# Start of the layer-1 key/value projection: engine assignment for the first panel's low half, with masks, decode scratch and the memory-key load rearranged

A Trainium2 kernel in raw Bass, reviewed for correctness before it was run.

## The reference

~~~python
import math
import jax, jax.numpy as jnp
from jax import lax
import numpy as np
D_MODEL = 1024
BATCH = 1
SEQ = 512
DEPTH = 2
DEC_BATCH = 8
DEC_SEQ = 1
PAST_LEN = 1024
PAGE_SIZE = 128
N_A = DEPTH // 2
HEAD_DIM = 64
MIX_WIDTH = D_MODEL
MEM_HEADS = 4
MEM_WIDTH = MEM_HEADS * HEAD_DIM
SEQ_WIDTH = MIX_WIDTH - MEM_WIDTH
SSM_GROUP = 16
SSM_GROUPS = SEQ_WIDTH // SSM_GROUP
SSM_STATE = 64
FOX_HEADS = SEQ_WIDTH // HEAD_DIM
N_MEM = 256
D_FF = (11 * D_MODEL) // 4
CONV_W = 3
Q_BLOCK = 128
EPS = 1e-6
NEG_INF = -1e30
EIG_CLIP = -1e-4
ATTN_SCALE = HEAD_DIM ** -0.5
kernel_name = 's5_fox_yoco_decoder_step'
F32 = jnp.float32
def rmsnorm(x, g):
    xf = x.astype(F32)
    y = xf * lax.rsqrt(jnp.mean(xf * xf, axis=-1, keepdims=True) + EPS)
    return y.astype(x.dtype) * g
def s5_discretize(lam_re, lam_im, log_dt, b_re, b_im):
    lr = jnp.minimum(lam_re.astype(F32), EIG_CLIP)
    li = lam_im.astype(F32)
    dt = jnp.exp(log_dt.astype(F32))[:, None]
    mag = jnp.exp(lr * dt)
    ar = mag * jnp.cos(li * dt)
    ai = mag * jnp.sin(li * dt)
    den = lr * lr + li * li
    nr = ar - 1.0
    fr = (nr * lr + ai * li) / den
    fi = (ai * lr - nr * li) / den
    br = b_re.astype(F32)
    bi = b_im.astype(F32)
    bbr = fr[..., None] * br - fi[..., None] * bi
    bbi = fr[..., None] * bi + fi[..., None] * br
    return ar, ai, bbr, bbi
def _ssm_combine(e1, e2):
    a1r, a1i, b1r, b1i = e1
    a2r, a2i, b2r, b2i = e2
    return (a2r * a1r - a2i * a1i, a2r * a1i + a2i * a1r,
            a2r * b1r - a2i * b1i + b2r, a2r * b1i + a2i * b1r + b2i)
def s5_mix(u, h0r, h0i, lam_re, lam_im, log_dt, b_re, b_im, c_re, c_im, d_skip, w_glu, b_glu):
    bsz, t, _ = u.shape
    ar, ai, bbr, bbi = s5_discretize(lam_re, lam_im, log_dt, b_re, b_im)
    uf = u.astype(F32).reshape(bsz, t, SSM_GROUPS, SSM_GROUP)
    bu_r = jnp.einsum('btgc,gpc->btgp', uf, bbr)
    bu_i = jnp.einsum('btgc,gpc->btgp', uf, bbi)
    a_r = jnp.broadcast_to(ar, (1, t) + ar.shape)
    a_i = jnp.broadcast_to(ai, (1, t) + ai.shape)
    pr, pim, hr, hi = lax.associative_scan(_ssm_combine, (a_r, a_i, bu_r, bu_i), axis=1)
    h0r = h0r.astype(F32)[:, None]
    h0i = h0i.astype(F32)[:, None]
    hr = hr + pr * h0r - pim * h0i
    hi = hi + pr * h0i + pim * h0r
    y = (jnp.einsum('btgp,gcp->btgc', hr, c_re.astype(F32))
         - jnp.einsum('btgp,gcp->btgc', hi, c_im.astype(F32)))
    y = y.reshape(bsz, t, SEQ_WIDTH) + d_skip.astype(F32) * u.astype(F32)
    y = jax.nn.gelu(y).astype(u.dtype)
    y = y * jax.nn.sigmoid(y @ w_glu + b_glu)
    return y, hr[:, -1], hi[:, -1]
def mem_kv(mem, g, w):
    kv = rmsnorm(mem, g) @ w
    k, v = jnp.split(kv, 2, axis=-1)
    shape = mem.shape[:2] + (MEM_HEADS, HEAD_DIM)
    return k.reshape(shape), v.reshape(shape)
def mem_attention(q, mk, mv):
    s = jnp.einsum('bthd,bmhd->bhtm', q, mk).astype(F32) * ATTN_SCALE
    p = jax.nn.softmax(s, axis=-1).astype(mv.dtype)
    return jnp.einsum('bhtm,bmhd->bthd', p, mv)
def shared_kv(s, g, w_kv, b_f):
    bsz, t, _ = s.shape
    z = rmsnorm(s, g) @ w_kv
    k = z[..., :SEQ_WIDTH].reshape(bsz, t, FOX_HEADS, HEAD_DIM)
    v = z[..., SEQ_WIDTH:2 * SEQ_WIDTH].reshape(bsz, t, FOX_HEADS, HEAD_DIM)
    logf = jax.nn.log_sigmoid(z[..., 2 * SEQ_WIDTH:].astype(F32) + b_f.astype(F32)).astype(s.dtype)
    return k, v, logf
def fox_block(q, k, v, cq, ck, qpos, kpos):
    s = jnp.einsum('bqhd,bkhd->bhqk', q, k).astype(F32) * ATTN_SCALE
    s = s + jnp.transpose(cq, (0, 2, 1))[..., None] - jnp.transpose(ck, (0, 2, 1))[:, :, None, :]
    mask = kpos[None, :] <= qpos[:, None]
    s = jnp.where(mask, s, NEG_INF)
    p = jax.nn.softmax(s, axis=-1).astype(v.dtype)
    return jnp.einsum('bhqk,bkhd->bqhd', p, v)
def fox_prompt(q, k, v, logf):
    bsz, t, h, dh = q.shape
    nb = t // Q_BLOCK
    c = jnp.cumsum(logf.astype(F32), axis=1)
    qb = q.reshape(bsz, nb, Q_BLOCK, h, dh).swapaxes(0, 1)
    cqb = c.reshape(bsz, nb, Q_BLOCK, h).swapaxes(0, 1)
    pos = jnp.arange(t, dtype=jnp.int32)
    posb = pos.reshape(nb, Q_BLOCK)
    out = lax.map(lambda blk: fox_block(blk[0], k, v, blk[1], c, blk[2], pos), (qb, cqb, posb))
    return out.swapaxes(0, 1).reshape(bsz, t, h, dh)
def fox_sample(q, k_new, v_new, logf_new, k_past, v_past, logf_past):
    k = jnp.concatenate([k_past, k_new.astype(k_past.dtype)], axis=1)
    v = jnp.concatenate([v_past, v_new.astype(v_past.dtype)], axis=1)
    logf = jnp.concatenate([logf_past.astype(F32), logf_new.astype(F32)], axis=1)
    c = jnp.cumsum(logf, axis=1)
    t_new = q.shape[1]
    total = k.shape[1]
    past = total - t_new
    kpos = jnp.arange(total, dtype=jnp.int32)
    return fox_block(q, k, v, c[:, past:], c, kpos[past:], kpos)
def causal_dwconv(u, prev, w, b):
    t = u.shape[1]
    ext = jnp.concatenate([prev.astype(u.dtype), u], axis=1)
    y = ext[:, 0:t] * w[0]
    for j in range(1, CONV_W):
        y = y + ext[:, j:j + t] * w[j]
    return y + b, ext[:, t:]
def conv_ffn(h, w_up, cw, cb, w_down, prev):
    u = h @ w_up
    y, new_prev = causal_dwconv(u, prev, cw, cb)
    g, val = jnp.split(y, 2, axis=-1)
    return (jax.nn.silu(g) * val) @ w_down, new_prev
def run_trunk(x, mem_ks, mem_vs, ssm_r0, ssm_i0, conv_prev, fox_attend, p):
    bsz, t, _ = x.shape
    new_r, new_i, new_conv = [], [], []
    kv_rows = None
    for l in range(DEPTH):
        if l == N_A:
            kv_rows = shared_kv(x, p['kv_norm'], p['w_kv'], p['b_f'])
        h = rmsnorm(x, p['norm_mix_pre'][l])
        z = h @ p['w_in'][l]
        z_seq = z[..., :SEQ_WIDTH]
        q_mem = z[..., SEQ_WIDTH:].reshape(bsz, t, MEM_HEADS, HEAD_DIM)
        if l < N_A:
            seq_out, hr, hi = s5_mix(z_seq, ssm_r0[l], ssm_i0[l], p['lam_re'][l], p['lam_im'][l],
                                     p['log_dt'][l], p['b_re'][l], p['b_im'][l], p['c_re'][l],
                                     p['c_im'][l], p['d_skip'][l], p['w_glu'][l], p['b_glu'][l])
            new_r.append(hr)
            new_i.append(hi)
        else:
            q = z_seq.reshape(bsz, t, FOX_HEADS, HEAD_DIM)
            seq_out = fox_attend(q, kv_rows[0], kv_rows[1], kv_rows[2]).reshape(bsz, t, SEQ_WIDTH)
        mem_out = mem_attention(q_mem, mem_ks[l], mem_vs[l]).reshape(bsz, t, MEM_WIDTH)
        o = jnp.concatenate([seq_out.astype(x.dtype), mem_out.astype(x.dtype)], axis=-1) @ p['w_out'][l]
        x = x + rmsnorm(o, p['norm_mix_post'][l])
        f, cp = conv_ffn(rmsnorm(x, p['norm_ffn_pre'][l]), p['w_up'][l], p['conv_w'][l],
                         p['conv_b'][l], p['w_down'][l], conv_prev[l])
        new_conv.append(cp)
        x = x + rmsnorm(f, p['norm_ffn_post'][l])
    return x, jnp.stack(new_r), jnp.stack(new_i), jnp.stack(new_conv), kv_rows
def setup_inputs(seed: int = 0) -> dict:
    key = jax.random.key(seed)
    ks = iter(jax.random.split(key, 48))
    def nrm(shape, scale):
        return jax.random.normal(next(ks), shape, F32) * scale
    n_pages = PAST_LEN // PAGE_SIZE
    n_used = DEC_BATCH * n_pages
    n_pool = n_used + max(1, n_used // 4)
    f2 = 2 * D_FF
    g, pp, cc = SSM_GROUPS, SSM_STATE, SSM_GROUP
    d = D_MODEL
    out = {}
    out['x_prompt'] = nrm((BATCH, SEQ, d), 1.0)
    out['x_sample'] = nrm((DEC_BATCH, DEC_SEQ, d), 1.0)
    out['state_ssm_re'] = nrm((N_A, DEC_BATCH, g, pp), 0.5)
    out['state_ssm_im'] = nrm((N_A, DEC_BATCH, g, pp), 0.5)
    out['cache_k'] = nrm((n_pool, PAGE_SIZE, FOX_HEADS, HEAD_DIM), 1.0)
    out['cache_v'] = nrm((n_pool, PAGE_SIZE, FOX_HEADS, HEAD_DIM), 1.0)
    out['cache_logf'] = jax.nn.log_sigmoid(nrm((n_pool, PAGE_SIZE, FOX_HEADS), 1.0) + 2.5)
    out['cache_mem_k'] = nrm((DEPTH, DEC_BATCH, N_MEM, MEM_HEADS, HEAD_DIM), 1.0)
    out['cache_mem_v'] = nrm((DEPTH, DEC_BATCH, N_MEM, MEM_HEADS, HEAD_DIM), 1.0)
    out['state_ffn_conv'] = nrm((DEPTH, DEC_BATCH, CONV_W - 1, f2), 1.0)
    out['page_table'] = jax.random.permutation(next(ks), n_pool)[:n_used].reshape(DEC_BATCH, n_pages).astype(jnp.int32)
    out['mem_prompt'] = nrm((BATCH, N_MEM, d), 1.0)
    out['w_in'] = nrm((DEPTH, d, MIX_WIDTH), d ** -0.5)
    out['w_out'] = nrm((DEPTH, MIX_WIDTH, d), MIX_WIDTH ** -0.5)
    out['norm_mix_pre'] = 1.0 + nrm((DEPTH, d), 0.05)
    out['norm_mix_post'] = 1.0 + nrm((DEPTH, d), 0.05)
    out['norm_ffn_pre'] = 1.0 + nrm((DEPTH, d), 0.05)
    out['norm_ffn_post'] = 1.0 + nrm((DEPTH, d), 0.05)
    out['mem_norm'] = 1.0 + nrm((DEPTH, d), 0.05)
    out['w_mem_kv'] = nrm((DEPTH, d, 2 * MEM_WIDTH), d ** -0.5)
    out['lam_re'] = -0.5 + nrm((N_A, g, pp), 0.01)
    out['lam_im'] = math.pi * jnp.arange(pp, dtype=F32) + nrm((N_A, g, pp), 0.01)
    out['log_dt'] = jax.random.uniform(next(ks), (N_A, g), F32, math.log(1e-3), math.log(1e-1))
    out['b_re'] = nrm((N_A, g, pp, cc), (2.0 * cc) ** -0.5)
    out['b_im'] = nrm((N_A, g, pp, cc), (2.0 * cc) ** -0.5)
    out['c_re'] = nrm((N_A, g, cc, pp), 0.5)
    out['c_im'] = nrm((N_A, g, cc, pp), 0.5)
    out['d_skip'] = nrm((N_A, SEQ_WIDTH), 0.5)
    out['w_glu'] = nrm((N_A, SEQ_WIDTH, SEQ_WIDTH), SEQ_WIDTH ** -0.5)
    out['b_glu'] = nrm((N_A, SEQ_WIDTH), 0.01)
    out['kv_norm'] = 1.0 + nrm((d,), 0.05)
    out['w_kv'] = nrm((d, 2 * SEQ_WIDTH + FOX_HEADS), d ** -0.5)
    out['b_f'] = jax.random.uniform(next(ks), (FOX_HEADS,), F32, 1.0, 4.0)
    out['w_up'] = nrm((DEPTH, d, f2), d ** -0.5)
    out['conv_w'] = nrm((DEPTH, CONV_W, f2), CONV_W ** -0.5)
    out['conv_b'] = nrm((DEPTH, f2), 0.01)
    out['w_down'] = nrm((DEPTH, D_FF, d), D_FF ** -0.5)
    return out
def reference(x_prompt, x_sample, state_ssm_re, state_ssm_im, cache_k, cache_v, cache_logf,
              cache_mem_k, cache_mem_v, state_ffn_conv, page_table, mem_prompt,
              w_in, w_out, norm_mix_pre, norm_mix_post, norm_ffn_pre, norm_ffn_post,
              mem_norm, w_mem_kv, lam_re, lam_im, log_dt, b_re, b_im, c_re, c_im, d_skip,
              w_glu, b_glu, kv_norm, w_kv, b_f, w_up, conv_w, conv_b, w_down):
    p = dict(w_in=w_in, w_out=w_out, norm_mix_pre=norm_mix_pre, norm_mix_post=norm_mix_post,
             norm_ffn_pre=norm_ffn_pre, norm_ffn_post=norm_ffn_post, lam_re=lam_re, lam_im=lam_im,
             log_dt=log_dt, b_re=b_re, b_im=b_im, c_re=c_re, c_im=c_im, d_skip=d_skip,
             w_glu=w_glu, b_glu=b_glu, kv_norm=kv_norm, w_kv=w_kv, b_f=b_f, w_up=w_up,
             conv_w=conv_w, conv_b=conv_b, w_down=w_down)
    bp = x_prompt.shape[0]
    mem_pairs = [mem_kv(mem_prompt, mem_norm[l], w_mem_kv[l]) for l in range(DEPTH)]
    p_mem_k = jnp.stack([m[0] for m in mem_pairs])
    p_mem_v = jnp.stack([m[1] for m in mem_pairs])
    zeros_ssm = jnp.zeros((N_A, bp, SSM_GROUPS, SSM_STATE), F32)
    zeros_conv = jnp.zeros((DEPTH, bp, CONV_W - 1, 2 * D_FF), x_prompt.dtype)
    y_prompt, p_ssm_re, p_ssm_im, p_conv, p_kv = run_trunk(
        x_prompt, p_mem_k, p_mem_v, zeros_ssm, zeros_ssm, zeros_conv, fox_prompt, p)
    p_k, p_v, p_logf = p_kv
    bs = x_sample.shape[0]
    k_past = cache_k[page_table].reshape(bs, -1, FOX_HEADS, HEAD_DIM)
    v_past = cache_v[page_table].reshape(bs, -1, FOX_HEADS, HEAD_DIM)
    logf_past = cache_logf[page_table].reshape(bs, -1, FOX_HEADS)
    def fox_attend_sample(q, k_new, v_new, logf_new):
        return fox_sample(q, k_new, v_new, logf_new, k_past, v_past, logf_past)
    y_sample, s_ssm_re, s_ssm_im, s_conv, s_kv = run_trunk(
        x_sample, cache_mem_k, cache_mem_v, state_ssm_re, state_ssm_im, state_ffn_conv,
        fox_attend_sample, p)
    s_k, s_v, s_logf = s_kv
    return (y_prompt, y_sample, p_ssm_re, p_ssm_im, p_k, p_v, p_logf, p_mem_k, p_mem_v, p_conv,
            s_ssm_re, s_ssm_im, s_k, s_v, s_logf, s_conv)
_drawn_inputs = setup_inputs
def setup_inputs(seed=0):
    import zlib
    import numpy as np
    out = dict(_drawn_inputs(seed))
    spreads = {}
    factors = {'lam_re': 4.14, 'b_glu': 8.0, 'conv_b': 4.861}
    for name, (base, spread) in spreads.items():
        noise = np.random.default_rng([zlib.crc32(name.encode()), seed]).standard_normal(out[name].shape)
        drawn = base * np.exp(spread * noise) if base else spread * noise
        out[name] = __import__('jax').numpy.asarray(drawn.astype(out[name].dtype))
    for name, factor in factors.items():
        out[name] = (out[name] * factor).astype(out[name].dtype)
    return out
~~~

## The kernel before

This version passed the check below.

Parts that the change does not touch are left out, as marked.

~~~python
import math
from contextlib import ExitStack
import numpy as np
import concourse.bass as bass
from concourse import mybir
F32 = mybir.dt.float32
F32R = mybir.dt.float32r
BF16 = mybir.dt.bfloat16
I32 = mybir.dt.int32
ALU = mybir.AluOpType
ACT = mybir.ActivationFunctionType
AX = mybir.AxisListType
P = 128
T = 512
NB = 8
NT = T + NB
HALF = ((0, 264), (264, NT))
D = 1024
KD = D // P
DFF = 2816
KF = DFF // P
KH = KF // 2
SEQW = 768
KS = SEQW // P
HEADS = 12
MEMH = 4
DH = 64
NMEM = 256
PAST = 1024
PAGE = 128
PAGES = PAST // PAGE
GROUPS, STATE, CH = 48, 64, 16
PAIRS = GROUPS // 2
CHUNK = 8
NCH = T // CHUNK
THIRDS = 3
TP = PAIRS // THIRDS
TG = GROUPS // THIRDS
EPS = 1e-6
NEG = -1e30
SCALE = DH ** -0.5
TWO_PI = 2 * math.pi
ROUND = 12582912.0
PI_LO = 3.1415925
class Own:
# ... lines 46 to 57 left out
    def sync(self):
        self.eng.wait_ge(*self.last)
def phases():
    out = [("win0", KD, 8), ("memkv0", KD, 4), ("memkv1", KD, 4), ("glu", KS, 6), ("wout0", KD, 8)]
# ... lines 62 to 74 left out
def misc_jobs():
# ... lines 76 to 88 left out
    for l in range(2):
        if l == 0:
            jobs += [("mmaxT", l), ("mmax", l), ("mden", l), ("mpv", l), ("mfin", l)]
        else:
            jobs += [("qrow", l, a) for a in range(2)] + [("q", b, a) for b in range(2) for a in range(2)]
            jobs += [("qrow", l, 2)]
            for m in range(12):
                jobs += [("kvtok", m), ("kvsamp", m)]
# ... lines 97 to 106 left out
TURNED_OUT = [(c, a) for cs in ((0, 1), (2, 3, 4)) for a in range(2) for c in cs]
# ... lines 108 to 111 left out
FOX_PAIRS = HEADS // 2
# ... lines 113 to 121 left out
BANKS = [score_banks(l) for l in range(2)]
NBANKS = [len(b) for b in BANKS]
LAST = [{p: n for n, (p, _) in enumerate(b)} for b in BANKS]
FIRST = [{p: n for n, (p, _) in reversed(list(enumerate(b)))} for b in BANKS]
STEPS = [n + 3 for n in NBANKS]
BANK0 = (0, NBANKS[0])
MK = 6
MK_EARLY = 4
AREAS = range(4, 10)
KV_PAGE, QB_PAGE = 10, 11
EXTRA = range(12, 16)
TURNED_PAGE = 16
LF_HEAD = 8
K_EARLY = 30
Q_PANEL = {2: 3, 3: 6, 4: 9}
Q_STEP = {5: 4, 6: 9, 7: 15}
LOGF_AT, DECAY_AT = 2, 4
SPLITS_KV = 6 * KD + 3 * KS
LAST_READ = 2
ROOT_1, HI_NEXT, ROOT_PRE, RECIP_PRE = 4, 5, 10, 13
K_FIRST = (2, 3)
K_BEFORE_LO = (3, 4, 6, 8, 10, 12, 14, 16, 18, 20, 22, 24)
K_BEHIND = K_BEFORE_LO[2:] + (26, 28)
HALF_B = NB // 2
SOFT_AT = (2, 22)
PV_AT = (10, 12, 14, 16, 18, 20, *range(22, 40))
PV_BESIDE = len(PV_AT) // 4
MQ_AT = {31: (0,), 32: (1, 2), 33: (3, 4), 34: (5, 6), 35: (7,)}
MS_AT = 36
V_BESIDE_K = K_EARLY + 12
def value_step(n):
    i = (n - NB * PAGES) // 2
    return PV_AT[i] if i < len(PV_AT) else STEPS[1] + (i - len(PV_AT)) // 3
def page_loads():
    early, ks, vs = (0, 1, 2, 3, KV_PAGE), (0, 1, 2, 3, AREAS[5], TURNED_PAGE), AREAS[0:5]
    out = [(n, early[n % 5]) for n in range(K_EARLY)]
    nk, nv = K_EARLY, 0
    while nk < NB * PAGES:
        if nk < V_BESIDE_K or (nk + nv) % 5 in (0, 2, 4):
            out.append((nk, ks[(nk - K_EARLY) % 6]))
            nk += 1
        else:
# ... lines 164 to 174 left out
PAGE_LOADS = page_loads()
PAGE_BUFFER = dict(PAGE_LOADS)
LOADED_AT = {n: i for i, (n, _) in enumerate(PAGE_LOADS)}
def pair_count(l, p):
    return p + MEMH // 2 if l else p - FOX_PAIRS
def stat_cols(units):
    u = sorted(2 * qi + e for e, qi, _, _ in units)
    return slice(u[0], u[-1] + 1, u[-1] - u[0] or 1)
def scores_read(n):
    last = SOFT_AT[1]
    return K_EARLY + min(n, last) * (NB * PAGES - K_EARLY) // last
def page_buffer(n):
    return PAGE_BUFFER[n]
# ... lines 188 to 206 left out
def program(nc, I, O):
    PH, PANELS = phases()
    J, FJ = misc_jobs(), fox_jobs()
    ctx = ExitStack()
    with ctx:
        def sb(name, shape, dt=F32):
            return ctx.enter_context(nc.sbuf_tensor(name, shape, dt))
# ... lines 214 to 334 left out
        a = Arena(tables_at, tables_end)
        mb = [dict(v=a("mv0", [P, NB, 2, NMEM]), prod=a("mprod0", [P, 2, NMEM]), s_flat=a("ms0", [P, 2 * NB * MEMH + 32]),
                   dst=a("mdst0", [P, 8, NB * MEMH]), mask=a("mem_mask0", [P, NMEM]), vm=a("mvm0", [P, 2, NMEM])[:])]
        late = [a(f"mk0_{n}", [P, 2, NMEM]) for n in range(MK_EARLY, MK)]
        a = Arena(bp_at, bp_end)
        mb[0]["k"] = [a(f"mk0_{n}", [P, 2, NMEM]) for n in range(MK_EARLY)] + late
        a = Arena(free, top)
        h_hi = a("h_hi", [P, KH, NT], F32R)
# ... lines 343 to 354 left out
        after_heads = a.at
        lf = nc.alloc_sbuf_tensor_at("lf", [HEADS, 3, NT], F32, offset=kh_at + 4 * T * LF_HEAD)
        vtok = y[:, 0:6, :].rearrange("p a b -> p (a b)").rearrange("p (c h d) -> p c h d", c=4, h=HEADS)
        kvs = a("kvs", [P, 2, SEQW])
        lfs = a("lfs", [NB, HEADS])
        qb = [a("qb0", [P, SEQW])]
        keep = a.at
        kvT = a("kvT", [P, NT])
        ktok = [a(f"ktok{s}", [P, 4, P]) for s in range(2)]
        lft = a("lft", [P, 4, HEADS])
        kv_page = a("kv_page", [P, SEQW])
        a = Arena(mem_kT_at + 4 * 2 * NMEM, mem_kT_at + 4 * 2 * 2 * NMEM + 4 * 2 * 512)
        logf_at = a.at
        logf = a("logf", [P, NB, PAGES, HEADS])
        qb.append(a("qb1", [P, SEQW]))
        a = Arena(keep, top)
        heads.append(dict(prob=[a(f"prob{s}", [P, T]) for s in range(2)],
                          probT=[a(f"probT{s}", [P, T]) for s in range(2)],
                          onorm=[nc.alloc_sbuf_tensor_at("onorm", [P, 4, 2, DH], F32, offset=logf_at)] * 2))
        kvq = nc.alloc_sbuf_tensor_at("kvq", [NB, SEQW // 2], F32, offset=newconv_at)
        mba = Arena(free, after_heads)
        mb1 = dict(v=mba("mv1", [P, NB, 2, NMEM]))
        mk1 = mba("mk1", [P, NB, 2, NMEM])
        mb1["k"] = [mk1[:, b] for b in range(NB)]
        extra = [mba(f"extra{n}", [P, SEQW]) for n in range(len(EXTRA))]
        mb1.update(prod=mba("mprod1", [P, 2, NMEM]), s_flat=mba("ms1", [P, 2 * NB * MEMH + 32]),
                   dst=mba("mdst1", [P, 8, NB * MEMH]), mask=a("mem_mask1", [P, NMEM]))
        mb1["vm"] = mb1["prod"][:]
        mb.append(mb1)
        for m_ in mb:
            m_["s"] = m_["s_flat"][:, 0:2 * NB * MEMH].rearrange("p (b c h) -> p b c h", c=2, h=MEMH)
        areas = nc.alloc_sbuf_tensor_at("areas", [P, 6, KH * P], F32, offset=weights_at)
        spare = nc.alloc_sbuf_tensor_at("spare", [P, SEQW], F32, offset=(convw_at + 4 * 4 * 2 * KF + 31) // 32 * 32)
        turned = nc.alloc_sbuf_tensor_at("turned", [P, SEQW], F32, offset=x_hi_at + 4 * 6 * NT)
        page = [areas[:, 2 * n:2 * n + 2, KD * P:KH * P] for n in range(3)]
        page += [t.rearrange("p (a d) -> p a d", a=2) for t in (
            spare[:], *(areas[:, n, 0:SEQW] for n in range(len(AREAS))), kv_page[:],
            qb[1][:], *(e_[:] for e_ in extra), turned[:])]
        a = Arena(stats_at + 4 * NT, stats_end + 4 * NMEM)
        sc_flat = a("sc", [P, 2, HALF_B * (PAGES + 1) * HEADS + 32 - HEADS])
        sc = [sc_flat[:, i, 0:HALF_B * (PAGES + 1) * HEADS].rearrange("p (b g h) -> p b g h", g=PAGES + 1, h=HEADS)
              for i in range(2)]
        pre = a("pre", [P, NB, PAGES, HEADS])
        pre_page = pre.rearrange("p b g h -> p (b g h)").rearrange("p (a d) -> p a d", a=2)
        fst = a("fst", [P, 6, NB * HEADS])
        lmask = fst[0:NB, 4, :].rearrange("r (b h) -> r b h", h=HEADS)
        block_diag = nc.alloc_sbuf_tensor_at("block_diag", [P, SEQW // 2], F32, offset=newconv_at)[:]
        vm = rstd[:, 0:SEQW // 2]
        z_dram = nc.dram_tensor("z_scratch", [SEQW, NT], F32, kind="Internal").ap()
        y_dram = nc.dram_tensor("y_scratch", [SEQW, NT], F32, kind="Internal").ap()
        assert nc.sbuf_base == nc_base
        big = [ctx.enter_context(nc.psum_tensor(f"big{n}", [P, 512], F32)) for n in range(4)]
        misc = [ctx.enter_context(nc.psum_tensor(f"misc{n}", [P, 512], F32)) for n in range(4)]
        def sem(name):
            return ctx.enter_context(nc.semaphore(name))
# ... lines 410 to 415 left out
        S = {}
# ... lines 417 to 447 left out
        OFF = dict(mix_pre=0, mix_post=16, ffn_pre=32, ffn_post=48, mem=64, kv=80, dskip=88, bglu=94)
# ... lines 449 to 453 left out
        def _(sp):
# ... lines 455 to 650 left out
            def page_load(n):
                before = page_before(n)
                b, late = page_buffer(n), n >= NB * PAGES and (before is None or before < NB * PAGES)
                if late and b == KV_PAGE:
                    sp.wait_ge(s_("dp_ready"), 3)
                elif late and b in (QB_PAGE, TURNED_PAGE):
                    sp.wait_ge(s_("k_used"), NB * PAGES)
                elif before is not None and before < NB * PAGES:
                    sp.wait_ge(s_("k_used"), before + 1)
                elif before is not None:
                    sp.wait_ge(s_("v_used"), before - NB * PAGES + 1)
# ... lines 662 to 664 left out
            def beside_win1(i):
                if i == 5:
                    sp.wait_ge(panel_done, PH["win1"][2] + 1)
                    for n in range(5):
                        page_load(n)
            loaded = [5]
            def beside_kv(i):
# ... lines 672 to 680 left out
                used = K_BEHIND[i - 4] if i >= 4 else K_FIRST[i // 2] if i else 0
                while loaded[0] < K_EARLY and (page_before(loaded[0]) or 0) < used:
                    page_load(loaded[0])
                    loaded[0] += 1
            weights("win1", cols(I["w_in"][1]), beside_win1)
            wf = I["w_kv"].rearrange("(k p) n -> p k n", p=P)
            weights("kvf", lambda i: wf[:, :, 2 * SEQW:2 * SEQW + HEADS])
            weights("kv", cols(I["w_kv"]), beside_kv)
            for n in range(loaded[0], K_EARLY):
                page_load(n)
            sp.wait_ge(panel_done, PH["kv"][2] + 12)
            ahead = [(O["prompt_v"][0, c * P:(c + 1) * P], vtok[:, c, :, 0:DH]) for c in range(4)]
            ahead += [(O[n].rearrange("b t h d -> (b t) (h d)"), kvs[0:NB, i, :]) for i, n in enumerate(("sample_k", "sample_v"))]
            last_area = max(n for n, b in PAGE_LOADS if b in AREAS)
            first_extra = min(n for n, b in PAGE_LOADS if b in EXTRA)
            for n, _ in PAGE_LOADS[K_EARLY:]:
                if n == first_extra:
                    sp.wait_ge(s_("s_done"), BANK0[1] + FIRST[1][FOX_PAIRS])
                    load(mk1[:].rearrange("p b c n -> p (b c) n"),
                         I["cache_mem_k"][1].rearrange("b (c p) h d -> p (b c) (h d)", p=P), "mk1_in")
                page_load(n)
                if K_EARLY + 6 <= n < K_EARLY + 12:
                    store(*ahead[n - K_EARLY - 6])
                elif n == 27 * NB * PAGES // 16:
                    mem_v(1, mb[1])
            sp.wait_ge(s_("v_used"), last_area + 1 - NB * PAGES)
            weights("wout1", cols(I["w_out"][1]))
            ffn_weights(1)
            for i, (c, a_) in enumerate(TURNED_OUT):
                sp.wait_ge(s_("ytok_ready"), i + 1)
                dst = O["y_prompt"][0, c * P:(c + 1) * P, :] if c < 4 else O["y_sample"].rearrange("b t d -> (b t) d")
                store(dst[:, 512 * a_:512 * a_ + 512], ytok[c][0:(P if c < 4 else NB), 512 * a_:512 * a_ + 512])
# ... lines 713 to 717 left out
        def _(pool):
# ... lines 719 to 733 left out
            own.tell(pool.affine_select(out=sel[:], in_=sel[:], compare_op=ALU.not_equal, fill=1.0, base=0,
                                        pattern=[[-1, NB], [0, P]], channel_multiplier=1), s_("consts"), 1)
            def lo(q, slot, kb):
                pool.wait_ge(hi_made, q + 1)
                pool.tensor_tensor(w_lo[slot][:, 0:kb, :], raw[slot][:, 0:kb, :],
# ... lines 739 to 749 left out
            def s5_tables():
# ... lines 751 to 786 left out
                for t in range(THIRDS):
                    doubling(32, slice(t * TP, t * TP + TP))
                    own.eng.sem_inc(s_("table_ready"), 1)
            def mem_mask(m):
                own.do(pool.memset(m["mask"][:], 0.0))
                own.sync()
# ... lines 793 to 798 left out
            def s5_beside():
# ... lines 800 to 841 left out
                own.sync()
                mem_mask(mb[0])
                kb, _, base, _ = PH["glu"]
                for i in range(2):
                    lo(base + i, (base + i) % 2, kb)
                add_z(THIRDS - 1)
            def k_products(first, stop):
                for n in range(first, stop):
                    b = n // PAGES
                    if n % PAGES == 0:
                        pool.wait_ge(s_("qb_ready"), b + 1)
                    pool.wait_ge(s_(page_in(n)[0]), page_in(n)[1])
                    p = page_at(n)
                    own.tell(pool.tensor_tensor(p, p, qb[b % 2][:].rearrange("p (a d) -> p a d", a=2), ALU.mult),
                             s_("k_product"), n + 1)
            def diagonal():
                pool.wait_ge(s_("k_used"), K_EARLY)
                own.do(pool.memset(block_diag, 0.0))
                own.sync()
                for q in range(4):
                    mask = block_diag[32 * q:32 * q + HEADS, :].rearrange("p (h d) -> p h d", d=DH)
                    own.do(pool.affine_select(out=mask, in_=mask, compare_op=ALU.not_equal, fill=1.0,
                                              base=-(HEADS // 2) * (q // 2),
                                              pattern=[[-1, HEADS // 2], [0, DH]], channel_multiplier=1))
                    own.sync()
                own.mark(s_("blocks_set"))
                mem_mask(mb[1])
            def head_zeros(i):
                if i in (3, 4):
                    pool.wait_ge(lo_made, PH["win1"][2] + i + 1)
                if i == 3:
                    for s in range(2):
                        pool.wait_ge(s_(f"crows_out{s}"), 32 * (6 - s))
                    own.tell(pool.memset(kh[DH:P, :, :], 0.0), s_("heads_set"), 1)
                    own.sync()
                elif i == 4:
                    own.tell(pool.memset(qh[DH:P, :, :], 1.0), s_("heads_set"), 2)
                    own.sync()
                elif i == 5:
                    own.tell(pool.memset(kvs[:], 0.0), s_("heads_set"), 3)
            for name, (kb, n, base, _) in PH.items():
                if name == "win1":
                    lo(base, base % 2, kb)
                    lo(base + 1, (base + 1) % 2, kb)
                    for i in range(2, n):
                        lo(base + i, (base + i) % 2, kb)
                        head_zeros(i)
                    continue
                if name == "kv":
                    for i in range(n):
                        if i == 1:
                            pool.wait_ge(s_("xlo_made"), SPLITS_KV)
                        k_products(K_BEFORE_LO[i - 1] if i else 0, K_BEFORE_LO[i])
                        lo(base + i, (base + i) % 2, kb)
                    k_products(K_BEFORE_LO[n - 1], K_EARLY + 2)
                    diagonal()
                    k_products(K_EARLY + 2, NB * PAGES)
                    continue
                if name == "win0":
                    s5_tables()
                    s5_beside()
                    continue
                if name in ("memkv0", "memkv1"):
                    continue
                first = 2 if name in ("glu", "up00", "up10") or n <= 2 else 0
                for i in range(min(first, n) if name != "glu" else 0):
                    lo(base + i, (base + i) % 2, kb)
                if n > first:
                    with pool.Fori(0, (n - first) // 2) as it:
                        for half in range(2):
                            lo(it * 2 + (base + first + half), (base + half) % 2, kb)
        @block.vector
        def _(dve):
            own = Own(dve, dve_step)
            do, tell, sync, mark = own.do, own.tell, own.sync, own.mark
            V = dve
# ... lines 918 to 921 left out
            def sum_step(m):
# ... lines 923 to 929 left out
                tell(ins, s_("sq_used"), stat[0] + 2)
            def lo(q):
                kb, slot = KD, q % 2
                dve.wait_ge(hi_made, q + 1)
# ... lines 934 to 976 left out
            LR, X1, TH, MAG, SN, CS, R8, FR, FI, T0, T1, T2, R1, R2, UR, UI = range(16)
            def cmul(o_r, o_i, a_r, a_i, b_r, b_i, t0, conj=False, neg_i=False):
                tt(o_r, a_r, b_r, ALU.mult)
                tt(t0, a_i, b_i, ALU.mult)
# ... lines 981 to 1012 left out
            def s5_factor():
                dve.wait_ge(s_("pole_ready"), 1)
                AR, AI = pw_r[:, :, 1], pw_i[:, :, 1]
# ... lines 1016 to 1072 left out
                do(V.tensor_tensor(gt, gt, time_order(y[:, m, :]), ALU.mult))
                do(V.tensor_tensor(gate[:, m, T:NT], gate[:, m, T:NT], y[:, m, T:NT], ALU.mult))
                mark(s_("gated"))
            def time_order(tile):
                return tile[:, 0:T].rearrange("p (j k) -> p k j", j=CHUNK)
            def mem_q():
                dve.wait_ge(s_("s5_zero"), 3)
                evac(("qrow", 0, 1), qrow[0:NB, SEQW:D], bank(("qrow", 0, 1))[0:NB, 256:512])
                sync()
                mark(s_("qrow_ready"))
            def mem_sample(l, m, b):
                if l:
                    dve.wait_ge(s_("mk1_in"), 16)
                else:
                    dve.wait_ge(s_(f"mkpage_in{b % MK}"), 16 * (b // MK + 1))
                full(dve, ("mq", l, b))
                q_b = bank(("mq", l, b))[:, 0:256].unsqueeze(1).to_broadcast([P, 2, 256])
                ins = V.tensor_tensor(m["prod"][:], m["k"][b if l else b % MK][:], q_b, ALU.mult)
                freed(own, ins, ("mq", l, b))
                sync()
                tell(V.tensor_reduce(m["s"][:, b], m["prod"][:].rearrange("p c (h d) -> p c h d", d=DH), AX.X,
                                     ALU.add), s_("mk_used"), NB * l + b + 1)
                sync()
            def mem_max(l, m):
                sv = m["s_flat"][:, 0:2 * NB * MEMH]
# ... lines 1098 to 1118 left out
            def decode_max(s, st, H, nb=NB):
                do(V.tensor_reduce(st[:, 0, 0:nb * H].rearrange("p (b h) -> p b h", h=H),
                                   s.rearrange("p b g h -> p b h g"), AX.X, ALU.max))
                sync()
                mark(s_("dmax1"))
            def decode_spread(st, H, jT, n, nb=NB):
                BH = nb * H
                mx, dg = st[:, 1, 0:BH], st[:, 2, 0:BH]
                full(dve, jT)
                freed(own, V.tensor_reduce(mx[0:BH, 0:1], bank(jT)[0:BH, 0:P], AX.X, ALU.max), jT)
                sync()
                tell(V.tensor_scalar(dg[0:BH, :], ident[0:BH, 0:BH], mx[0:BH, 0:1], None, ALU.mult, ALU.bypass),
# ... lines 1131 to 1207 left out
            def pre_norm(name, l):
                for k in range(KD):
                    split_lo(k, x[:, k, :], gain(name, k, l))
            def read_panel(q, dst_of, mult=True):
                slot = q % 2
                dve.wait_ge(panel_done, q + 1)
# ... lines 1214 to 1419 left out
            def ffn(l):
                for f in range(2):
                    _, n, base, _ = PH[f"up{l}{f}"]
                    step0, r = own.n, None
                    K = 10
# ... lines 1425 to 1484 left out
            BH = NB * HEADS
            def past_sums():
# ... lines 1487 to 1489 left out
                for pg in range(1, PAGES):
                    tt(pre[:, :, pg, :], pre[:, :, pg - 1, :], logf[:, :, pg - 1, :], ALU.add)
                tot = fst[:, 3, 0:BH].rearrange("p (b h) -> p b h", h=HEADS)
                tt(tot, pre[:, :, PAGES - 1, :], logf[:, :, PAGES - 1, :], ALU.add)
            def past_decay():
                evac(("dtot",), fst[:, 5, 0:BH], bank(("dtot",))[:, 0:BH])
                sync()
                past_decay_half(0)
            def past_decay_half(a_):
                cq = fst[:, 5, 0:BH].rearrange("p (b h) -> p b h", h=HEADS)
                full(dve, ("dc", a_))
                bs = slice(4 * a_, 4 * a_ + 4)
                src = bank(("dc", a_))[:, 0:384].rearrange("p (b g h) -> p b g h", b=4, h=HEADS)
                freed(own, V.tensor_tensor(pre[:, bs], cq[:, bs].unsqueeze(2).to_broadcast([P, 4, PAGES, HEADS]),
                                           src, ALU.subtract), ("dc", a_))
            def new_scores(part):
                snew, idneg = fst[0:NB, 0, 0:HEADS], fst[0:NB, 0, 16:16 + NB]
                own_page = sc_flat[0:NB, :, 0:HALF_B * (PAGES + 1) * HEADS].rearrange(
                    "r i (b g h) -> r i b g h", g=PAGES + 1, h=HEADS)[:, :, :, PAGES, :]
                of_all = [NB, 2, HALF_B, HEADS]
                if part < 2:
                    tt(kvq[:], kvs[0:NB, 0, 384 * part:384 * part + 384], qrow[0:NB, 384 * part:384 * part + 384],
                       ALU.mult)
                    do(V.tensor_reduce(snew[:, 6 * part:6 * part + 6], kvq[:].rearrange("p (h d) -> p h d", d=DH), AX.X,
                                       ALU.add))
                elif part == 2:
                    do(V.memset(sc_flat[:, :, HALF_B * (PAGES + 1) * HEADS:], 0.0))
                    for i in range(2):
                        do(V.memset(sc[i][:, :, PAGES, :], NEG))
                    do(V.tensor_scalar(idneg, ident[0:NB, 0:NB], -NEG, NEG, ALU.mult, ALU.add))
                    ts(snew, snew, SCALE, None, ALU.mult, ALU.bypass)
                else:
                    idb, neg = (t_.rearrange("r (i b) -> r i b", i=2).unsqueeze(3).to_broadcast(of_all)
                                for t_ in (ident[0:NB, 0:NB], idneg))
                    tt(own_page, idb, snew.unsqueeze(1).unsqueeze(1).to_broadcast(of_all), ALU.mult)
                    tt(own_page, own_page, neg, ALU.add)
                sync()
            done = [0]
            def k_scores(upto):
                for n in range(done[0], upto):
                    dve.wait_ge(s_("k_product"), n + 1)
                    b = n // PAGES
                    tell(V.tensor_reduce(sc[b // HALF_B][:, b % HALF_B, n % PAGES, :].rearrange("p (a h) -> p a h", a=2),
                                         page_at(n).rearrange("p a (h d) -> p a h d", d=DH), AX.X, ALU.add),
                         s_("k_used"), n + 1)
                done[0] = upto
            for m in range(8):
                q = PH["win1"][2] + m
                slot = q % 2
                dve.wait_ge(panel_done, q + 1)
# ... lines 1540 to 1554 left out
                elif m == 5:
                    sync()
                    mark(s_("q1_ready"))
                elif m == 6:
                    evac(("qrow", 1, 0), qrow[0:NB, 0:512], bank(("qrow", 1, 0))[0:NB, :])
                    evac(("qrow", 1, 1), qrow[0:NB, 512:SEQW], bank(("qrow", 1, 1))[0:NB, 0:256])
                    sync()
                    mark(s_("qrow_ready"))
                    k_scores(K_FIRST[0])
            sync()
            mark(s_("q1_ready"))
            pre_norm("kv", 0)
            k_scores(K_FIRST[1])
            q = PH["kvf"][2]
            dve.wait_ge(panel_done, q + 1)
            z_, m_, l_ = lf[:, 0, :], lf[:, 1, :], lf[:, 2, :]
            do(V.tensor_tensor(z_[:, 0:264], big[2 * (q % 2)][0:HEADS, 0:264], rstd[0:HEADS, 0:264], ALU.mult))
            tell(V.tensor_tensor(z_[:, 264:NT], big[2 * (q % 2) + 1][0:HEADS, 0:256], rstd[0:HEADS, 264:NT], ALU.mult),
                 panel_read, q + 1)
            sync()
            dve.wait_ge(s_("bf_in"), 16)
            ts(z_, z_, bf[:, 0:1], None, ALU.add, ALU.bypass)
            tell(V.scalar_tensor_tensor(m_, z_, -1.0, z_, ALU.mult, ALU.min), s_("nabs_ready"), 1)
            def log_forget():
                dve.wait_ge(s_("log_made"), 1)
# ... lines 1580 to 1582 left out
            def decay_row():
                do(V.tensor_tensor_scan(z_[:, 0:T], l_[:, 0:T], m_[:, 0:T], 0.0, ALU.mult, ALU.subtract))
                sync()
                mark(s_("c_ready"))
                evac(("qrow", 1, 2), qrow[0:NB, SEQW:D], bank(("qrow", 1, 2))[0:NB, 0:256])
                sync()
                mark(s_("qrow_ready"))
            dve.wait_ge(s_("heads_set"), 3)
            def kv_out(m):
# ... lines 1592 to 1599 left out
                mark(s_("ktok_ready" if m < 6 else "vtok_ready"))
                evac(("kvsamp", m), kvs[0:NB, m // 6, (m % 6) * P:(m % 6 + 1) * P], bank(("kvsamp", m))[0:NB, 0:P])
                if m == LOGF_AT:
                    full(dve, ("logf",))
# ... lines 1604 to 1710 left out
        def _(act):
            own = Own(act, act_step)
            do, tell, sync, mark = own.do, own.tell, own.sync, own.mark
            A = act
            stat = [0, 0, 0]
            def hi(kb, half_c, it=None):
                slot = half_c % 2
                if it is None:
                    q, loads = half_c, half_c // 2 + 1
                else:
                    q, loads = it * 2 + half_c, it + (half_c // 2 + 1)
                act.wait_ge(raw_loaded[slot], loads * 16)
                if it is not None or q >= 2:
                    act.wait_ge(panel_done, q - 1)
                A.activation(w_hi[slot][:, 0:kb, :], raw[slot][:, 0:kb, :], ACT.Copy).then_inc(hi_made, 1)
            def run(name, work=None, ahead=True, started=True):
                kb, n, base, nxt = PH[name]
                work = work or (lambda it, half: None)
                if not started:
                    hi(kb, base)
                    hi(kb, base + 1)
                pairs = n // 2
                if pairs > 2:
                    with act.Fori(0, pairs - 1) as it:
                        for half in range(2):
                            hi(kb, base + half + 2, it)
                            work(it, half)
                for i in range(n - 2 if pairs > 2 else 0, n):
                    if i + 2 < n:
                        hi(kb, base + i + 2)
                    elif ahead:
                        hi(PH[nxt][0], base + i + 2)
                    work(i // 2, i % 2)
            def root_half(name, n):
                if stat[2] >= 2:
                    act.wait_ge(s_("rstd_ready"), 3 if stat[2] == 3 else stat[2] - 1)
                stat[2] += 1
                job, (c0, c1) = ("ms", name, n), HALF[n]
                full(act, job)
                freed(own, A.activation(sd[:, c0:c1], bank(job)[:, 0:c1 - c0], ACT.Sqrt, bias=eps[:, 0:1]), job)
            def root_halves(name):
                for n in range(2):
                    root_half(name, n)
# ... lines 1754 to 1763 left out
            def mem_hi(l, ks):
                for k in ks:
                    tell(A.activation(mem_x[l]["hi"][:, k, :], memT[:, k, :], ACT.Copy, scale=gain("mem", k, l)),
                         s_("mem_hi_made"), KD * l + k + 1)
            def c_copy(t):
# ... lines 1769 to 1969 left out
            def square_half(ph, m, n):
# ... lines 1971 to 1975 left out
                A.activation(sq[:, m % 2, c], y[:, m, c], ACT.Square).then_inc(s_("sq_last"), 1)
            def run_to_norm(ph, name, started=True):
                kb, n, base, nxt = PH[ph]
                n0 = stat[0]
# ... lines 1980 to 2015 left out
            def ffn(l):
                for f in range(2):
                    base = PH[f"up{l}{f}"][2]
                    done = 22 * l + 11 * f
                    def work(it, half):
                        fb = it + (f * KH + half * KF)
                        uu, yy = uc[half], yc[half]
# ... lines 2023 to 2030 left out
                        if half == 1:
                            act.wait_ge(s_("conv_made"), it * 2 + (2 * done + 1))
                            A.activation(sg[:], yc[0][:], ACT.Silu).then_inc(s_("silu_made"), 1)
                    run(f"up{l}{f}", work)
                    if f:
                        run_to_norm(f"down{l}1", f"d{l}")
                    else:
                        run(f"down{l}0")
                    own.n += 22
            run_to_norm("wout0", "o0")
# ... lines 2041 to 2051 left out
            def kv_work(m):
                act.wait_ge(s_("kvT_ready"), m + 1)
                if m == LF_HEAD // 2:
                    act.wait_ge(s_("aug_in"), 16)
                    act.wait_ge(s_("logf_ready"), 2)
                if m < 6:
                    do(A.activation(kh[0:DH, 2 * m, :], kvT[0:DH, 0:T], ACT.Copy, scale=SCALE))
                    tell(A.activation(kh[0:DH, 2 * m + 1, :], kvT[DH:P, 0:T], ACT.Copy, scale=SCALE), s_("kh_made"), m + 1)
            def first_queries(it, half):
                if isinstance(it, int) and half == 0:
                    copy_query(0)
                    copy_query(1)
            run("win1", first_queries)
            act.wait_ge(panel_done, PH["win1"][2] + 8)
            for k in range(KD):
                split_hi(k, x[:, k, :], gain("kv", k))
            kb, n, base, _ = PH["kv"]
            hi(KD, base + 1)
            act.wait_ge(s_("nabs_ready"), 1)
            do(A.activation(lf[:, 2, :], lf[:, 1, :], ACT.Exp))
            sync()
            tell(A.activation(lf[:, 2, :], lf[:, 2, :], ACT.Ln, bias=1.0), s_("log_made"), 1)
            for m in range(n):
                if m + 2 < n:
                    hi(KD, base + m + 2)
                kv_work(m)
                for b in Q_PANEL:
                    if Q_PANEL[b] == m:
                        copy_query(b)
            for s in range(2):
                act.wait_ge(s_(f"ktok_out{s}"), 48)
            act.wait_ge(s_("stored"), 16 * 13)
            act.wait_ge(panel_done, PH["kv"][2] + 12)
            soft(1, 0)
            for n in range(STEPS[1]):
# ... lines 2087 to 2091 left out
                if n == MS_AT + 3:
                    decode_exp(mb[1]["s"], 4)
                if n == 1:
                    act.wait_ge(s_("k_used"), K_EARLY)
                if n < NBANKS[1]:
                    copy_turned(1, n)
# ... lines 2098 to 2100 left out
                for p in LAST[1]:
                    if n == LAST[1][p] + 2:
                        head_hi(1, p)
            run_to_norm("wout1", "o1", started=False)
            post("wout1", "o1", "f1", "ffn_pre", 1)
            ffn(1)
# ... lines 2107 to 2115 left out
        def _(pe):
# ... lines 2117 to 2133 left out
            def all_read(frees, jobs):
                for n, free_ in enumerate(frees):
                    pe.wait_ge(free_, (jobs - n + len(frees) - 1) // len(frees))
            def product(q, slot, kb, rhs, cols, wait_k=None, free=True, each=None):
                pe.wait_ge(lo_made, q + 1)
                if free:
# ... lines 2140 to 2153 left out
            def product_by_halves(q, slot, kb, rhs, cols, wait_half):
# ... lines 2155 to 2163 left out
                ins.then_inc(panel_done, 1)
            def phase(name, rhs=xs_, cols=HALF, wait_k=None, wait_half=None, first=0, last=0):
                kb, n, base, _ = PH[name]
                peel = first if wait_k is None and wait_half is None else first + 2
                if base < 2 or n <= 2:
                    peel = n
# ... lines 2170 to 2191 left out
            def last_pair(name, rhs, stats):
                kb, n, base, _ = PH[name]
                for b_, (c0, c1) in enumerate(HALF):
                    for p_ in range(2):
                        q = base + n - 2 + p_
                        slot = q % 2
                        def part(k, n_):
                            xh, xl = rhs(k)
                            w, r = ((w_hi, xh), (w_hi, xl), (w_lo, xh))[n_]
# ... lines 2201 to 2342 left out
            W = NCH + NB
# ... lines 2344 to 2480 left out
            BM = NB * MEMH
# ... lines 2482 to 2560 left out
            def wout0_split(k):
                if k < KS:
                    x_split(k)
                else:
                    pe.wait_ge(s_("mem_done"), 1)
            phase("wout0", wait_k=wout0_split, last=2)
            nsplit[0] += KS
            last_pair("wout0", xs_, "o0")
# ... lines 2569 to 2610 left out
            BH = NB * HEADS
# ... lines 2612 to 2665 left out
            pe.wait_ge(s_("masks_ready"), 1)
            pe.wait_ge(panel_read, PH["kv"][2] + 12)
            def pv(i):
                b, pair = i // 4, i % 4
# ... lines 2670 to 2753 left out
            def samples_in(b_):
                if b_:
                    pe.wait_ge(s_("fox_done"), 1)
                    pe.wait_ge(s_("mem_done"), 2)
            phase("wout1", wait_half=samples_in, last=2)
            last_pair("wout1", xs_, "o1")
            ffn(1)
# ... lines 2761 to 2771 left out
OUTS = [
# ... lines 2773 to 2781 left out
def kernel(**inputs):
# ... lines 2783 to 2786 left out
    for name, a in inputs.items():
        a = np.ascontiguousarray(a)
        arrays[f"in_{name}"] = a
        ins[name] = nc.dram_tensor(f"in_{name}", a.shape, mybir.dt.from_np(a.dtype), kind="ExternalInput").ap()
    for name, shape in OUTS:
        outs[name] = nc.dram_tensor(f"out_{name}", shape, F32, kind="ExternalOutput").ap()
# ... lines 2793 to 2796 left out
~~~

## The change

The change shortens the path into the kv projection of layer 1. ScalarE makes the high half of the first kv panel in the middle of its splits of `x`, and VectorE instead of GpSimd makes that panel's low half right after `pre_norm("kv", 0)`. GpSimd builds the block-diagonal mask during `win1` and the memory mask after all key products, so its product stream is not interrupted. The scratch `kvq` moves into unused rows of `fst` to free the mask's memory, and the layer-1 memory keys arrive as two loads with separate semaphores so that the first samples can start sooner.

~~~diff
--- before.py
+++ after.py
@@ -137,8 +137,9 @@
 Q_STEP = {5: 4, 6: 9, 7: 15}
 LOGF_AT, DECAY_AT = 2, 4
 SPLITS_KV = 6 * KD + 3 * KS
 LAST_READ = 2
+KV_HI = 4
 ROOT_1, HI_NEXT, ROOT_PRE, RECIP_PRE = 4, 5, 10, 13
 K_FIRST = (2, 3)
 K_BEFORE_LO = (3, 4, 6, 8, 10, 12, 14, 16, 18, 20, 22, 24)
 K_BEHIND = K_BEFORE_LO[2:] + (26, 28)
@@ -370,9 +371,8 @@
         a = Arena(keep, top)
         heads.append(dict(prob=[a(f"prob{s}", [P, T]) for s in range(2)],
                           probT=[a(f"probT{s}", [P, T]) for s in range(2)],
                           onorm=[nc.alloc_sbuf_tensor_at("onorm", [P, 4, 2, DH], F32, offset=logf_at)] * 2))
-        kvq = nc.alloc_sbuf_tensor_at("kvq", [NB, SEQW // 2], F32, offset=newconv_at)
         mba = Arena(free, after_heads)
         mb1 = dict(v=mba("mv1", [P, NB, 2, NMEM]))
         mk1 = mba("mk1", [P, NB, 2, NMEM])
         mb1["k"] = [mk1[:, b] for b in range(NB)]
@@ -695,10 +695,13 @@
             first_extra = min(n for n, b in PAGE_LOADS if b in EXTRA)
             for n, _ in PAGE_LOADS[K_EARLY:]:
                 if n == first_extra:
                     sp.wait_ge(s_("s_done"), BANK0[1] + FIRST[1][FOX_PAIRS])
-                    load(mk1[:].rearrange("p b c n -> p (b c) n"),
-                         I["cache_mem_k"][1].rearrange("b (c p) h d -> p (b c) (h d)", p=P), "mk1_in")
+                    for i in range(2):
+                        bs = slice(HALF_B * i, HALF_B * i + HALF_B)
+                        load(mk1[:, bs].rearrange("p b c n -> p (b c) n"),
+                             I["cache_mem_k"][1][bs].rearrange("b (c p) h d -> p (b c) (h d)", p=P),
+                             "mk1_rest_in" if i else "mk1_in")
                 page_load(n)
                 if K_EARLY + 6 <= n < K_EARLY + 12:
                     store(*ahead[n - K_EARLY - 6])
                 elif n == 27 * NB * PAGES // 16:
@@ -854,9 +857,8 @@
                     p = page_at(n)
                     own.tell(pool.tensor_tensor(p, p, qb[b % 2][:].rearrange("p (a d) -> p a d", a=2), ALU.mult),
                              s_("k_product"), n + 1)
             def diagonal():
-                pool.wait_ge(s_("k_used"), K_EARLY)
                 own.do(pool.memset(block_diag, 0.0))
                 own.sync()
                 for q in range(4):
                     mask = block_diag[32 * q:32 * q + HEADS, :].rearrange("p (h d) -> p h d", d=DH)
@@ -864,9 +866,8 @@
                                               base=-(HEADS // 2) * (q // 2),
                                               pattern=[[-1, HEADS // 2], [0, DH]], channel_multiplier=1))
                     own.sync()
                 own.mark(s_("blocks_set"))
-                mem_mask(mb[1])
             def head_zeros(i):
                 if i in (3, 4):
                     pool.wait_ge(lo_made, PH["win1"][2] + i + 1)
                 if i == 3:
@@ -878,8 +879,10 @@
                     own.tell(pool.memset(qh[DH:P, :, :], 1.0), s_("heads_set"), 2)
                     own.sync()
                 elif i == 5:
                     own.tell(pool.memset(kvs[:], 0.0), s_("heads_set"), 3)
+                elif i == 6:
+                    diagonal()
             for name, (kb, n, base, _) in PH.items():
                 if name == "win1":
                     lo(base, base % 2, kb)
                     lo(base + 1, (base + 1) % 2, kb)
@@ -891,12 +894,12 @@
                     for i in range(n):
                         if i == 1:
                             pool.wait_ge(s_("xlo_made"), SPLITS_KV)
                         k_products(K_BEFORE_LO[i - 1] if i else 0, K_BEFORE_LO[i])
-                        lo(base + i, (base + i) % 2, kb)
-                    k_products(K_BEFORE_LO[n - 1], K_EARLY + 2)
-                    diagonal()
-                    k_products(K_EARLY + 2, NB * PAGES)
+                        if i:
+                            lo(base + i, (base + i) % 2, kb)
+                    k_products(K_BEFORE_LO[n - 1], NB * PAGES)
+                    mem_mask(mb[1])
                     continue
                 if name == "win0":
                     s5_tables()
                     s5_beside()
@@ -1081,9 +1084,9 @@
                 sync()
                 mark(s_("qrow_ready"))
             def mem_sample(l, m, b):
                 if l:
-                    dve.wait_ge(s_("mk1_in"), 16)
+                    dve.wait_ge(s_("mk1_rest_in" if b >= HALF_B else "mk1_in"), 16)
                 else:
                     dve.wait_ge(s_(f"mkpage_in{b % MK}"), 16 * (b // MK + 1))
                 full(dve, ("mq", l, b))
                 q_b = bank(("mq", l, b))[:, 0:256].unsqueeze(1).to_broadcast([P, 2, 256])
@@ -1507,12 +1510,14 @@
                 own_page = sc_flat[0:NB, :, 0:HALF_B * (PAGES + 1) * HEADS].rearrange(
                     "r i (b g h) -> r i b g h", g=PAGES + 1, h=HEADS)[:, :, :, PAGES, :]
                 of_all = [NB, 2, HALF_B, HEADS]
                 if part < 2:
-                    tt(kvq[:], kvs[0:NB, 0, 384 * part:384 * part + 384], qrow[0:NB, 384 * part:384 * part + 384],
-                       ALU.mult)
-                    do(V.tensor_reduce(snew[:, 6 * part:6 * part + 6], kvq[:].rearrange("p (h d) -> p h d", d=DH), AX.X,
-                                       ALU.add))
+                    kvq = fst[0:NB, 1:3, :].rearrange("r a b -> r (a b)")
+                    for i in range(2 * part, 2 * part + 2):
+                        c = slice(3 * DH * i, 3 * DH * i + 3 * DH)
+                        tt(kvq, kvs[0:NB, 0, c], qrow[0:NB, c], ALU.mult)
+                        do(V.tensor_reduce(snew[:, 3 * i:3 * i + 3], kvq.rearrange("p (h d) -> p h d", d=DH), AX.X, ALU.add))
+                        sync()
                 elif part == 2:
                     do(V.memset(sc_flat[:, :, HALF_B * (PAGES + 1) * HEADS:], 0.0))
                     for i in range(2):
                         do(V.memset(sc[i][:, :, PAGES, :], NEG))
@@ -1563,8 +1568,9 @@
                     k_scores(K_FIRST[0])
             sync()
             mark(s_("q1_ready"))
             pre_norm("kv", 0)
+            lo(PH["kv"][2])
             k_scores(K_FIRST[1])
             q = PH["kvf"][2]
             dve.wait_ge(panel_done, q + 1)
             z_, m_, l_ = lf[:, 0, :], lf[:, 1, :], lf[:, 2, :]
@@ -1722,9 +1728,9 @@
                 act.wait_ge(raw_loaded[slot], loads * 16)
                 if it is not None or q >= 2:
                     act.wait_ge(panel_done, q - 1)
                 A.activation(w_hi[slot][:, 0:kb, :], raw[slot][:, 0:kb, :], ACT.Copy).then_inc(hi_made, 1)
-            def run(name, work=None, ahead=True, started=True):
+            def run(name, work=None, ahead=True, started=True, last=True):
                 kb, n, base, nxt = PH[name]
                 work = work or (lambda it, half: None)
                 if not started:
                     hi(kb, base)
@@ -1737,9 +1743,9 @@
                             work(it, half)
                 for i in range(n - 2 if pairs > 2 else 0, n):
                     if i + 2 < n:
                         hi(kb, base + i + 2)
-                    elif ahead:
+                    elif ahead and (last or i < n - 1):
                         hi(PH[nxt][0], base + i + 2)
                     work(i // 2, i % 2)
             def root_half(name, n):
                 if stat[2] >= 2:
@@ -2060,13 +2066,15 @@
             def first_queries(it, half):
                 if isinstance(it, int) and half == 0:
                     copy_query(0)
                     copy_query(1)
-            run("win1", first_queries)
+            run("win1", first_queries, last=False)
             act.wait_ge(panel_done, PH["win1"][2] + 8)
+            kb, n, base, _ = PH["kv"]
             for k in range(KD):
                 split_hi(k, x[:, k, :], gain("kv", k))
-            kb, n, base, _ = PH["kv"]
+                if k == KV_HI:
+                    hi(KD, base)
             hi(KD, base + 1)
             act.wait_ge(s_("nabs_ready"), 1)
             do(A.activation(lf[:, 2, :], lf[:, 1, :], ACT.Exp))
             sync()
~~~

## The check

The check is the build for the chip, then a run in the instruction-level simulator with its race detector on. The run must end, and the outputs must be finite and agree with the reference within bounds. The ways it can end:

A. it passes
B. a data race: two accesses to the same memory (SBUF, PSUM or DRAM) that nothing orders, a PSUM bank conflict among them
C. a semaphore race: a wait that different increments can meet, or an increment or clear that is not ordered with a wait and can change what the wait sees
D. deadlock or hang: instructions wait on each other for ever, whether the build finds the cycle, the simulator stops, or the run times out
E. NaN or inf turns up in an output or on the way
F. wrong values: finite, but they differ from the reference by more than the check allows
G. a read of memory that was never written or still holds another tile's data, or an access out of bounds
H. the build refuses the kernel: no space, an operand or instruction that the hardware rules do not allow, or a check of the builder such as low-precision accumulation
I. the chip stops the program with an error

## The review, before the run

**`lo_made`, the riskiest place.** For `win1`, `kvf` and `kv`, GpSimd alone used to raise this counter, so program order fixed which panel each count stood for. Now GpSimd raises it for `kvf`, VectorE for kv panel 0 (`lo(PH["kv"][2])`), and GpSimd again from kv panel 1 (`if i:`). Call kv panel 0 number q. TensorE waits `pe.wait_ge(lo_made, q + 1)`. Both hand-overs between engines must be ordered.

- *`kvf` on GpSimd, then q on VectorE.* This is ordered. At `m == 6` VectorE runs `k_scores(K_FIRST[0])`, which waits for `k_product`. GpSimd makes those products after its `kvf` subtraction, and VectorE's new `lo` comes later in its own order.
- *q on VectorE, then q+1 on GpSimd.* Before its `lo`, GpSimd waits for `xlo_made >= SPLITS_KV`, page 3, and `hi_made >= q + 2`.
  - `xlo_made` comes from the splits in `pre_norm`, which VectorE issues before `lo(q)`.
  - Page 3 is among the first five loads, with no `k_used` wait behind it.
  - `hi(KD, base + 1)` on ScalarE waits for the raw load and for `panel_done >= q`. That means `kvf` is finished, and `kvf` needs the splits but not `w_lo` of panel q.
  - `nabs_ready`, which does follow VectorE's `lo`, is waited for only after that `hi`.

In the visible code nothing makes GpSimd's increment for q+1 follow VectorE's for q. The wait for q+1 counts could therefore be met by the wrong panel. TensorE would then read an unfinished `w_lo`. If the weight loader reuses a raw slot on the same count, it could overwrite `raw` under VectorE.

In time the order looks comfortable. VectorE needs about 1.2 µs for 1024 fp32 elements. GpSimd must first see `kvf` end, a ScalarE copy of about 1 µs and one product. The values would probably be right, but a detector that judges order rather than time should object. The hidden tails of `lo` and `weights` could hold a missing wait, though the change adds none.

**Checked and found safe**

- `w_hi`/`w_lo` slot of q: `hi` waits `panel_done >= q - 1`, so the last `win1` panel has been read. VectorE then waits on `hi_made`.
- ScalarE order: `last=False` skips exactly one `hi`, for i = 7. It is issued once after split 4, so `hi_made` still counts panels in order. The raw load it waits for previously arrived without needing these splits, so there is no cycle.
- `block_diag` over `newconv`: at i = 3 GpSimd already waits for `crows_out0` at 192 and `crows_out1` at 160. That is 11 groups of 32, which covers 5632/512 groups of conv rows. The mask is built at i = 6, later in the same order, and `kvq` no longer lives there.
- `kvq`: `fst[0:NB, 1:3, :]` holds 192 floats, equal to `3 * DH`. Four passes cover 12 heads. `sync()` follows each reduce before the scratch is rewritten. `snew` and `idneg` are in row 0, `tot`, `lmask` and `cq` in rows 3 to 5.
- `mem_mask1`: it lies at floats 2048–2304 from `keep`, over `kv_page` at 1592–2360. The last early page there is 29. Page 63 reuses the buffer of page 57, so its load waits `k_used >= 58`, and GpSimd multiplies page 63 before writing the mask. The reader needs the mask only after step 36, while keys end near step 22. Its completion mark is hidden, a small residual doubt.
- `mk1`: two halves of four samples, separate semaphores, each waited for at 16. The `b >= HALF_B` choice matches the slices.
- Shapes, dtypes and numerics: the same subtraction on another engine, and reductions of 64 elements as before.

**Least trust:** the hand-over of `lo_made` from VectorE to GpSimd between kv panels 0 and 1.

Chances: A 36%, B 7%, C 47%, D 3%, E 1%, F 2%, G 1%, H 2%, I 1%.

Forecast: C

## The result

The version failed with a semaphore race.

~~~text
SemaphoreRace: Pool (I-3665) increments semaphore 103:lo_made from 100 to 101 and is not ordered after SP (I-1056)'s wait for it >= 100, which can be met by DVE (I-5337) (incremented it to 100) and also by this update: on hardware the wait may pass after either.
~~~

## The repair

A later version passed the same check. Against the failing version:

~~~diff
--- before.py
+++ after.py
@@ -888,18 +888,19 @@
                     lo(base + 1, (base + 1) % 2, kb)
                     for i in range(2, n):
                         lo(base + i, (base + i) % 2, kb)
                         head_zeros(i)
                     continue
                 if name == "kv":
                     for i in range(n):
                         if i == 1:
                             pool.wait_ge(s_("xlo_made"), SPLITS_KV)
+                            pool.wait_ge(lo_made, base + 1)
                         k_products(K_BEFORE_LO[i - 1] if i else 0, K_BEFORE_LO[i])
                         if i:
                             lo(base + i, (base + i) % 2, kb)
                     k_products(K_BEFORE_LO[n - 1], NB * PAGES)
                     mem_mask(mb[1])
                     continue
                 if name == "win0":
                     s5_tables()
                     s5_beside()
~~~

## Why

The fault is a counter that changes hands without an order. The change adds `lo(PH["kv"][2])` to VectorE after `pre_norm("kv", 0)`. It also puts `if i:` before GpSimd's `lo(base + i, (base + i) % 2, kb)`. Both engines therefore raise `lo_made` at neighbouring counts. In the version before, GpSimd raised it for all kv panels, so its program order tied each count to one panel.

**The numbers.** The phases visible at the head of `phases()` hold 8 + 4 + 4 + 6 + 8 = 30 panels, and the FFN phases of layer 0 are left out. The message supplies the rest. VectorE's increment to 100 fits kv panel 0 as panel 99, so that `base` is 99 and `kvf`, one panel earlier, is 98. GpSimd's `lo(base + 1, …)` is then the update from 100 to 101, and `kvf`'s own increment took the counter to 99.

**The events.**
1. GpSimd finishes `kvf`'s low half, and `lo_made` is 99.
2. VectorE's `lo` for panel 99 should make it 100. GpSimd's `lo` for panel 100 should make it 101.
3. In trip `i == 1`, before that `lo`, GpSimd waits for `s_("xlo_made"), SPLITS_KV`, for a page, and for `hi_made`. The splits behind `xlo_made` are issued before VectorE's `lo`. `hi(KD, base + 1)` on ScalarE waits for a raw load and for `panel_done >= 99`, which is `kvf`. None of these follows VectorE's increment.
4. GpSimd's increment could therefore come first and turn 99 into 100. SP's wait for `>= 100` would pass on it, although panel 99's low half might be unfinished.

In the simulated run VectorE was in fact first. The detector objects because SP's wait could also have been met by the other update. SP's wait lies in left-out lines. The likely reading is the weight loader holding back a reload of the `raw` slot that panel 99 uses.

**The repair.** The one added line, `pool.wait_ge(lo_made, base + 1)`, stands in the `i == 1` trip before GpSimd's first kv `lo`. It waits for 100. GpSimd's own earlier increments end at 99, so only VectorE's can complete that count. GpSimd's step to 101 now follows VectorE's step to 100, and SP's wait means panel 99 again. Later GpSimd increments follow in program order. This is a cure, because it adds the missing order.

It makes no cycle in the visible code. VectorE's `lo` waits for `hi_made >= 100`. ScalarE gives that after split 4, and it asks only for the raw load and the last `win1` panel. The next VectorE step, `k_scores(K_FIRST[1])`, needs products 0 to 2, which GpSimd issues in trip `i == 0`, before the new wait.

The hand-over the other way, from `kvf` on GpSimd to VectorE, needed no repair. `k_scores(K_FIRST[0])` already waits for products that GpSimd makes after `kvf`.

**Not involved.** The earlier `diagonal()`, the later `mem_mask(mb[1])`, `kvq` inside `fst`, the two `mk1` loads, and `last=False` with `KV_HI` are untouched by the repair, and the repaired version passes with them.

**Not settled.** The report names only SP. TensorE's `pe.wait_ge(lo_made, q + 1)` for panel 99 asks for the same 100 and had the same weakness. Whether the detector would have reported it as well is not shown. What SP does after its wait is not shown either.

## On a chip

It could do harm on a chip. The message says the wait may pass after either update, and the Trainium skill's page "Trainium Architecture — The Big Picture" says that engines run in parallel and synchronise only through semaphores. TensorE could read an unfinished `w_lo`, and SP could presumably reload `raw` too early (an inference from left-out lines). In the run shown VectorE came first, and GpSimd must wait for `kvf` and a ScalarE copy, so wrong data would probably be rare; no chip run is shown.

## The review in hindsight

The review was right, in both letter and place. The deciding step was to ask, for each wait of GpSimd before its `lo` of the second panel, whether it follows VectorE's increment: "In the visible code nothing makes GpSimd's increment for q+1 follow VectorE's for q." It did this in both directions, and the other hand-over was rightly closed through `k_scores(K_FIRST[0])`.

Two points remain. It put TensorE's wait first and the weight loader as an "If", while the tool named SP; TensorE's wait for 100 had the same weakness and the loader's wait lies in left-out lines, so neither was a mistake. It also left 36% on a pass, partly because "The hidden tails of `lo` and `weights` could hold a missing wait". The race report shows that no left-out line gave that order. The caution was fair for lines left out.

Its remark that the values would probably be right agrees with the message, in which VectorE made the step to 100.

## What to carry to other kernels

When one job in a series moves to another engine, look at the counter the series shares. A wait for a count does not name a certain job when a later job's increment can come before that job's, so check every change of engine in both directions. A wait on something the other engine issued before its increment, such as `xlo_made` here, does not order the increment itself. Here the repair made the second engine wait for the first one's count, which no other increment could complete, and that version passed; check the same point before copying it.
